# A change to a kernel

A Trainium2 kernel in raw Bass. Each change is traced through the code before it is run; then its result is given, and at the end why.

## The inputs

From the reference program:

~~~python
D_MODEL = 1024
BATCH = 1
SEQ = 512
DEPTH = 1
A_GROUPS = 4
A_GROUP_DIM = 128
A_WIDTH = A_GROUPS * A_GROUP_DIM
CHUNK = 128
N_HEADS = 4
HEAD_DIM = 128
B_WIDTH = N_HEADS * HEAD_DIM
KV_LATENT = 256
ROT_DIM = HEAD_DIM // 4
IDX_HEADS = 4
IDX_DIM = 64
IDX_ROT = IDX_DIM // 4
TOPK_MAX = 256
Q_BLOCK = 128
ROPE_THETA = 500000.0
N_BRANCHES = 2
PEER_HEADS = 8
PEER_KEY_DIM = 256
PEER_HALF = PEER_KEY_DIM // 2
N_KEYS = 128
N_EXPERTS = N_KEYS * N_KEYS
PEER_TOPK = 16
PEER_BLOCK = 128
EPS = 1e-6
SPLITS = (A_WIDTH, A_WIDTH, B_WIDTH, KV_LATENT, IDX_HEADS * IDX_DIM, IDX_DIM, IDX_HEADS, N_BRANCHES * D_MODEL)
IN_WIDTH = sum(SPLITS)
SPLIT_OFFSETS = tuple(int(o) for o in np.cumsum(SPLITS)[:-1])
D_MIX = D_MODEL
NEG = -1e30
FORCE = 1e6
F_FLOOR = 1e-30
NSA_HEADS = 8
NSA_KV_GROUPS = 2
NSA_HD = 64
CMP_LEN = 32
CMP_STRIDE = 16
CMP_HID = 256
SEL_BLOCK = 64
SEL_TOPK = 16
SEL_QBLOCK = 32
WINDOW = 512
WIN_QBLOCK = 128
HG_HEADS = 4
HG_DK = 128
HG_DV = 128
HG_CHUNK = 64
def setup_inputs(seed=0):
    out = dict(first_inputs(seed))
    for name, value in second_inputs(seed + 1).items():
        if name != "x":
            out[name + "_2"] = value
    return out
def setup_inputs(seed=0):
    import zlib
    import numpy as np
    out = dict(_drawn_inputs(seed))
    spreads = {}
    factors = {'norm1_g': 2.828,
     'v_norm_g': 7.087,
     'v_norm_b': 7.105,
     'kv_norm_g': 8.0,
     'q_norm_g': 8.0,
     'k_norm_g': 8.0,
     'norm2_g': 15.238,
     'ffn1_norm_2': 6.747,
     'mix_norm_2': 4.979,
     'cmp_pos_k_2': 200.0,
     'cmp_pos_v_2': 200.0,
     'hgrn_out_norm_2': 25.679,
     'ffn2_norm_2': 25.129,
     'final_norm_2': 21.615}
    for name, (base, spread) in spreads.items():
        noise = np.random.default_rng([zlib.crc32(name.encode()), seed]).standard_normal(out[name].shape)
        drawn = base * np.exp(spread * noise) if base else spread * noise
        out[name] = __import__('jax').numpy.asarray(drawn.astype(out[name].dtype))
    for name, factor in factors.items():
        out[name] = (out[name] * factor).astype(out[name].dtype)
    return out
~~~

## The kernel

This version passes the check below. Parts that the changes do not touch are left out, as marked.

~~~python
from contextlib import ExitStack
import concourse.bass as bass
from concourse import mybir
from concourse.alu_op_type import AluOpType as ALU
ACT = mybir.ActivationFunctionType
AX = mybir.AxisListType
F32 = mybir.dt.float32
F32R = mybir.dt.float32r
I32 = mybir.dt.int32
U32 = mybir.dt.uint32
P = 128
SEQ = 512
D = 1024
KC = D // P
EPS = 1e-6
D_FF = 2752
PANEL = KC * P
RING = 4
# ... lines 19 to 57 left out
def three_products(pe, out, w_high, w_low, x_high, x_low, first, last, skip=False):
    pe.matmul(out, w_high, x_high, start=first, stop=False, skip_group_check=skip)
    pe.matmul(out, w_high, x_low, start=False, stop=False, skip_group_check=skip)
    return pe.matmul(out, w_low, x_high, start=False, stop=last, skip_group_check=skip)
# ... lines 62 to 83 left out
        self.hT, self.hi, self.lo, self.ahead = hT, hi, lo, ahead
        self.gain, self.gain_landed, self.gain_count = gain
        self.high, self.split = self.sems = [c.sem(f"{name}_plain_high"), c.sem(f"{name}_plain_split")]
# ... lines 87 to 101 left out
class FirstPanel:
    def __init__(self, c, name, first, hi, lo, high, split):
        self.first, self.turn, self.hi, self.lo, self.high, self.split = first, first.loads, hi, lo, high, split
        self.begun, self.begun_low = self.sems = [c.sem(f"{name}_begun"), c.sem(f"{name}_begun_low")]
    def high_part(self, act):
        act.wait_ge(self.first.landed, 16 * self.turn)
        act.copy(self.hi[:, :PIECE], self.first.raw[:, :PIECE]).then_inc(self.begun, 1)
        act.copy(self.hi[:, PIECE:], self.first.raw[:, PIECE:]).then_inc(self.high, 1)
# ... lines 110 to 121 left out
class NormStage:
    def __init__(self, c, name, hT, gain, sum_ps, sq, xn, stat, rstd=None):
        self.hT, self.sum_ps, self.sq, self.xn = hT, sum_ps, sq, xn
        self.gain, self.gain_landed, self.gain_count = gain
        self.ones = c.sb(f"{name}_ones", [P, P])
        self.stat = stat
        self.rstd = stat[:, 0, :] if rstd is None else rstd
# ... lines 129 to 134 left out
    def gpsimd(self, pool):
        pool.memset(self.ones[:], 1.0).then_inc(self.ones_ready, 1)
    def scalar_squares(self, act):
        for k in range(KC):
            if k >= 2:
                act.wait_ge(self.sq_added, max(1, k - 2))
            act.activation(self.sq[:, k % 2, :], self.hT[:, k, :], ACT.Square).then_inc(self.sq_ready, 1)
    def scalar_root(self, act):
        act.wait_ge(self.mean_ready, 1)
        act.activation(self.stat[:, 1, :], self.stat[:, 0, :], ACT.Sqrt).then_inc(self.root_ready, 1)
# ... lines 145 to 151 left out
    def vector_inverse(self, dve):
        dve.wait_ge(self.sum_ready, 1)
        dve.tensor_scalar(self.stat[:, 0, :], self.sum_ps[:], 1.0 / D, EPS, ALU.mult, ALU.add
                          ).then_inc(self.mean_ready, 1)
        dve.wait_ge(self.root_ready, 1)
        dve.reciprocal(self.rstd, self.stat[:, 1, :]).then_inc(self.rstd_ready, 1)
        dve.wait_ge(self.rstd_ready, 1)
        self.wait_gain(dve)
    def tensor(self, pe):
        pe.wait_ge(self.ones_ready, 1)
        pe.wait_ge(self.sq_added, KC - 1)
        pe.matmul(self.sum_ps[:], self.ones[:], self.stat[:, 1, :], start=True, stop=True
# ... lines 164 to 168 left out
def ffn_stage(nc, first, name, hT, plain, up_w, down_w, norm_g, then_load=None, final=None, spare=None, then_plain=None):
    R = 3
    x_hi, x_lo = plain.hi, plain.lo
    n_up, n_hid = up_w.shape[0] - 1, up_w.shape[0] // 2
    n_all = n_up + n_hid
    H = D_FF % P
    LAST = n_hid - 1
    with ExitStack() as ctx:
        c = Chip(nc, ctx)
        raw = c.sb(f"{name}_raw", [P, R, PANEL])
        if spare is None:
# ... lines 180 to 183 left out
        g_hi = c.sb(f"{name}_g_hi", [P, n_hid, SEQ], F32R)
        g_lo = c.sb(f"{name}_g_lo", [P, n_hid, SEQ], F32R)
        scaled = c.sb(f"{name}_scaled", [P, 2, 2, SEQ])
        prod = c.sb(f"{name}_prod", [P, 2, SEQ])
        banks = [c.ps(f"{name}_bank{f}", [P, SEQ]) for f in range(KC)]
        u_ps = [banks[4:6], banks[6:8]]
        norm = NormStage(c, name, hT, norm_g, banks[0], scaled[:, 0], prod, c.sb(f"{name}_stat", [P, 2, SEQ]))
        landed = [c.sem(f"{name}_landed{s}") for s in range(R)]
        (high, split, used, gate_scaled, up_scaled, act_done, prod_done, hid_high, hid_split,
         y_done, evicted) = named = [c.sem(f"{name}_{x}") for x in (
             "high", "split", "used", "gate_scaled", "up_scaled", "act_done", "prod_done", "hid_high",
             "hid_split", "y_done", "evicted")]
# ... lines 196 to 198 left out
        if final is not None:
            last_gain, last_landed, last_count = final[0]
            ident = c.sb(f"{name}_ident", [P, P])
            small = c.sb(f"{name}_small", [P, 2, TILES])
            root_of_one = c.sb(f"{name}_root_of_one", [P, 1])
# ... lines 204 to 211 stand in the diff
                    "squared", "pool_added", "vector_added", "summed", "mean", "root", "inverse", "spread",
                    "spread_copied", "times_gain", "normed", "pool_normed", "stored", "const")]
            named = [*named, *final_sems]
        def raw_of(k):
            return raw[:, k % R, :] if k else first.raw[:]
        def loads_of(k):
            return sum(2 if i in (n_up - 1, n_all - 1) else 1 for i in range(1, k + 1) if i % R == k % R)
        def high_part(act, k):
# ... lines 220 to 223 left out
            act.copy(hi[:, k % R, :], raw_of(k)).then_inc(high, 1)
        def low_part(dve, k):
            dve.wait_ge(high, k + 1)
            if k == n_all - 1:
# ... lines 228 to 232 left out
        def ahead(j):
            return [k for k in range(2 * j + 2, 2 * j + 4) if k < n_all]
        with nc.Block(no_gpsimd_drain=then_plain is not None) as block:
            @block.sync
            def _(sp):
                SEMAPHORES.zero(sp)
                for k in range(1, n_all):
                    if k >= R:
                        sp.wait_ge(split, k - R + 1)
                    if k == n_up - 1:
                        both = raw[:, k % R, :].rearrange("p (c two h) -> p c two h", two=2, h=H)
                        for half in range(2):
                            src = up_w[k + half].rearrange("p (c two h) -> p c two h", two=2, h=H)[:, :, 0, :]
                            sp.dma_start(both[:, :, half, :], src).then_inc(landed[k % R], 16)
                    elif k == n_all - 1:
                        for half in range(2):
                            sp.dma_start(raw[half * H:(half + 1) * H, k % R, :], down_w(k - n_up)[:H]
                                         ).then_inc(landed[k % R], 16)
                    else:
                        src = up_w[k] if k < n_up else down_w(k - n_up)
                        sp.dma_start(raw[:, k % R, :], src).then_inc(landed[k % R], 16)
                if then_load is not None:
                    then_load(sp)
# ... lines 256 to 267 stand in the diff
                norm.gpsimd(pool)
                if final is not None:
                    pool.memset(ident[:], 0.0).then_inc(const, 1)
# ... lines 271 to 285 stand in the diff
                        then_plain.low_of_scaled(pool, f, spare_scaled[f])
            @block.scalar
            def _(act):
                panel0.high_part(act)
                plain.wait_gain(act)
# ... lines 291 to 298 left out
                for j in range(n_hid):
# ... lines 300 to 303 left out
                    rows = slice(0, H if j == LAST else P)
                    act.activation(scaled[rows, j % 2, 0, :], scaled[rows, j % 2, 0, :], ACT.Silu).then_inc(act_done, 1)
                    act.wait_ge(prod_done, j + 1)
                    if j == LAST:
                        act.copy(g_hi[H:, j, :], prod[rows, j % 2, :])
                    act.copy(g_hi[rows, j, :], prod[rows, j % 2, :]).then_inc(hid_high, 1)
                for k in range(2 * n_hid + 2, n_all):
                    high_part(act, k)
                if then_plain is not None:
                    then_plain.wait_gain(act)
                    for f in range(then_plain.ahead):
                        act.wait_ge(evicted, f + 1)
# ... lines 316 to 335 stand in the diff
                panel0.low_part(dve)
                for kc in range(plain.ahead, KC):
                    plain.low_part(dve, kc)
                    if kc == max(3, plain.ahead):
                        low_part(dve, 1)
# ... lines 341 to 344 left out
                for j in range(n_hid):
# ... lines 346 to 350 left out
                    gate_rows = slice(0, H if j == LAST else P)
                    up_rows, up_bank = (slice(H, P), u_ps[j % 2][0]) if j == LAST else (slice(0, P), u_ps[j % 2][1])
# ... lines 353 to 364 left out
                    dve.wait_ge(hid_high, j + 1)
                    if j == LAST:
                        dve.tensor_tensor(g_lo[H:, j, :], prod[gate_rows, j % 2, :], g_hi[gate_rows, j, :].bitcast(F32),
                                          ALU.subtract)
                    dve.tensor_tensor(g_lo[gate_rows, j, :], prod[gate_rows, j % 2, :],
# ... lines 370 to 392 stand in the diff
                    j = k // 2
                    if j >= 2:
                        pe.wait_ge(gate_scaled if k % 2 == 0 else up_scaled, j - 1)
                    if k:
                        pe.wait_ge(split, k + 1)
                    for kc in range(KC):
                        if k == 0:
                            panel0.wait_low(pe, kc)
                            if kc >= plain.ahead:
                                pe.wait_ge(plain.split, kc + 1)
                        cols = slice(kc * P, (kc + 1) * P)
# ... lines 404 to 414 stand in the diff
                for k in range(2, n_up):
                    up(k)
                for j in range(n_hid):
# ... lines 418 to 423 stand in the diff
                        cols = slice(f * P, (f + 1) * P)
                        if j == LAST:
                            pe.matmul(banks[f][:], hi[:, k % R, cols], g_hi[:, j, :], start=False, stop=False)
                            pe.matmul(banks[f][:], hi[:, k % R, cols], g_lo[:, j, :], start=False, stop=True
# ... lines 428 to 449 stand in the diff
        self.raw, self.hi, self.lo = raw, hi, lo
class PanelStream:
    def __init__(self, c, name, w, x_hi, x_lo, result, function, ring=None):
        self.w, self.x_hi, self.x_lo, self.result, self.n = w, x_hi, x_lo, result, w.shape[0]
        self.function = function
        if ring is None:
# ... lines 456 to 464 left out
        self.stored = [c.sem(f"{name}_stored{s}") for s in range(2)]
        self.high, self.split, self.product, self.active = (
            c.sem(f"{name}_{x}") for x in ("high", "split", "product", "active"))
        self.sems = [*self.landed, *self.stored, self.high, self.split, self.product, self.active]
    def take_banks(self, c, name):
        self.ps = [c.ps(f"{name}_ps{s}", [P, SEQ]) for s in range(2)]
    def start_store(self, sp):
        for s in self.stored:
            sp.sem_inc(s, 16)
    def load(self, sp, g, k, free=True):
# ... lines 475 to 478 left out
    def store(self, sp, g, k):
        sp.wait_ge(self.active, g * RING + k + 1 + 2)
        sp.dma_start(self.result[bass.ds(g * RING + k, 1)].rearrange("o p f -> p (o f)"), self.out[:, k % 2, :]
                     ).then_inc(self.stored[k % 2], 16)
# ... lines 483 to 487 left out
    def wait_stored(self, eng, n):
        for s in range(2):
            eng.wait_ge(self.stored[s], 16 + 16 * ((n + 1 - s) // 2))
# ... lines 491 to 507 left out
    def high_part(self, act, g, k):
# ... lines 509 to 511 left out
        act.copy(self.hi[:, s, :], self.raw[s]).then_inc(self.high, 1)
    def scalar(self, act, g, k, ends):
# ... lines 514 to 517 left out
        act.wait_ge(self.stored[s], g * (RING // 2 * 16) + 16 * (k // 2 + 1))
# ... lines 519 to 524 left out
    def tensor(self, pe, g, k, part=slice(0, KC)):
        s = k % RING
        if part.start == 0:
            pe.wait_ge(self.split, g * RING + (k + 1 + RING))
            pe.wait_ge(self.active, g * RING + (k + 1))
        for kc in range(part.start, part.stop):
            cols = slice(kc * P, (kc + 1) * P)
            last = three_products(pe, self.ps[k % 2][:], self.hi[:, s, cols], self.lo[:, s, cols],
                                  self.x_hi[:, kc, :], self.x_lo[:, kc, :], kc == 0, kc == KC - 1)
        if part.stop == KC:
            last.then_inc(self.product, 1)
class Attention:
    TURNED, WEIGHED, STORED = 2, 3, 4
    def __init__(self, c, name, units, ident, banks=2, pairs=False):
        self.pairs = pairs
        self.units, self.ident, self.banks = units, ident, banks
# ... lines 541 to 547 left out
        self.inverse = c.sb(f"{name}_inverse", [P, n])
        self.s_ps = [c.ps(f"{name}_s{i}", [P, SEQ]) for i in range(2)]
        self.t_ps = [c.ps(f"{name}_t{i}", [P, SEQ]) for i in range(banks)]
        self.o_ps = [c.ps(f"{name}_o{i}", [P, SEQ]) for i in range(2)]
        (self.scored, self.maxed, self.shifted, self.exped, self.turned, self.copied, self.weighted,
         self.inverted, self.gated, self.stored) = self.sems = [
            c.sem(f"{name}_{x}") for x in ("scored", "maxed", "shifted", "exped", "turned", "copied",
                                           "weighted", "inverted", "gated", "stored")]
        self.gated_units = 0
    def vector(self, dve, beside=None):
        n = len(self.units)
        for i in range(n + self.STORED):
            if i < n:
# ... lines 561 to 564 left out
                dve.tensor_tensor_reduce(out=self.biased[:, i % 2, :w], in0=self.s_ps[i % 2][:, :w], in1=u["bias"],
                                         scale=1.0, scalar=-3.0e38, op0=ALU.add, op1=ALU.max,
                                         accum_out=self.top[:, i:i + 1]).then_inc(self.maxed, 1)
                dve.wait_ge(self.maxed, i + 1)
                dve.tensor_scalar(self.shift[:, i:i + 1], self.top[:, i:i + 1], -u["scale"], None, ALU.mult
                                  ).then_inc(self.shifted, 1)
            if beside is not None:
                beside(i)
            if i >= self.STORED:
                j = i - self.STORED
                dve.wait_ge(self.exped, j + 1)
                u, inverse = self.units[j], self.inverse[:, j:j + 1]
                dve.reciprocal(inverse, self.total[:, j:j + 1]).then_inc(self.inverted, 1)
                dve.wait_ge(self.inverted, j + 1)
                if u["gate"] is not None:
                    self.gated_units += 1
                    dve.tensor_tensor(inverse, inverse, u["gate"], ALU.mult).then_inc(self.gated, 1)
# ... lines 582 to 584 left out
                if u["add"]:
                    dve.wait_ge(self.stored, j)
# ... lines 587 to 589 left out
                done.then_inc(self.stored, 1)
    def scalar(self, act, beside=None):
        n = len(self.units)
        for i in range(n + self.TURNED):
            if i >= self.TURNED:
# ... lines 595 to 599 left out
                act.copy(self.probsT[:, j % 2, :w], self.t_ps[j % self.banks][:, :w]).then_inc(self.copied, 1)
# ... lines 601 to 610 left out
    def tensor(self, pe, beside=None, between=None):
        n = len(self.units)
        for i in range(n + self.WEIGHED):
            if i < n and self.pairs and i % 2 == 0:
                if i >= 2:
                    pe.wait_ge(self.maxed, i)
                for u, bank in zip(self.units[i:i + 2], self.s_ps):
                    pe.matmul(bank[:, :u["width"]], u["q"], u["k"], start=True, stop=True).then_inc(self.scored, 1)
# ... lines 619 to 626 left out
            if self.TURNED <= i < n + self.TURNED:
                j = i - self.TURNED
                pe.wait_ge(self.exped, j + 1)
                if j >= self.banks:
                    pe.wait_ge(self.copied, j - self.banks + 1)
                for b in range(self.units[j]["width"] // P):
                    cols = slice(b * P, (b + 1) * P)
# ... lines 634 to 637 left out
            if i >= self.WEIGHED:
# ... lines 639 to 641 left out
                if j >= 2:
                    pe.wait_ge(self.stored, j - 1)
# ... lines 644 to 648 left out
def norm_and_project(nc, first, name, hT, x_hi, x_lo, gain, w, dst, plain, then_load=None, x_landed=None, ring=None,
                     lent=None):
    n = w.shape[0]
    R, BANKS = RING, 6
    with ExitStack() as ctx:
# ... lines 654 to 663 left out
        norm = NormStage(c, name, hT, gain, c.ps(f"{name}_sum", [P, SEQ]), c.sb(f"{name}_sq", [P, 2, SEQ]),
                         c.sb(f"{name}_xn", [P, 2, SEQ]), c.sb(f"{name}_stat", [P, 2, SEQ]))
        landed = [c.sem(f"{name}_landed{s}") for s in range(R)]
        high, split, product, taken = named = [c.sem(f"{name}_{x}") for x in ("high", "split", "product", "taken")]
# ... lines 668 to 671 left out
        def high_part(act, k):
# ... lines 673 to 676 left out
            act.copy(hi[k % R], raw_of(k)).then_inc(high, 1)
# ... lines 678 to 681 left out
        with nc.Block() as block:
# ... lines 683 to 701 left out
            def _(act):
# ... lines 703 to 715 left out
                for k in range(n):
                    if k + 5 < n:
                        high_part(act, k + 5)
                    if k < KC:
                        act.wait_ge(norm.xn_ready, k + 1)
                        act.copy(x_hi[:, k, :], norm.xn[:, k % 2, :]).then_inc(norm.x_high, 1)
# ... lines 722 to 757 left out
            def _(pe):
                for k in range(n):
# ... lines 760 to 763 left out
                    for kc in range(KC):
# ... lines 765 to 768 left out
                        cols = slice(kc * P, (kc + 1) * P)
# ... lines 770 to 775 left out
def project_onto(nc, first, name, x_hi, x_lo, w, hT, then_load, plain):
    n, R, BANKS = w.shape[0], RING, 4
    with ExitStack() as ctx:
        c = Chip(nc, ctx)
        raw = c.sb(f"{name}_raw", [P, R, PANEL])
        hi = c.sb(f"{name}_hi", [P, R, PANEL], F32R)
        lo = c.sb(f"{name}_lo", [P, R, PANEL], F32R)
        ps = [c.ps(f"{name}_ps{i}", [P, SEQ]) for i in range(BANKS)]
        landed = [c.sem(f"{name}_landed{s}") for s in range(R)]
        high, split, product, taken = named = [c.sem(f"{name}_{x}") for x in ("high", "split", "product", "taken")]
# ... lines 786 to 788 left out
        with nc.Block() as block:
# ... lines 790 to 798 left out
            def _(act):
# ... lines 800 to 804 left out
                for k in range(1, n):
# ... lines 806 to 808 left out
                    act.copy(hi[:, k % R, :], raw_of(k)).then_inc(high, 1)
# ... lines 810 to 830 left out
            def _(pe):
                for k in range(n):
# ... lines 833 to 836 left out
                    for kc in range(KC):
                        if k == 0:
                            panel0.wait_low(pe, kc)
                        cols = slice(kc * P, (kc + 1) * P)
# ... lines 841 to 848 left out
IDX_DIM = 64
TILES = SEQ // P
# ... lines 851 to 882 left out
class Gates:
    def __init__(self, c, first, w, x_hi, x_lo, out, result):
        self.first, self.turn = first, first.loads + 1
        self.w, self.x_hi, self.x_lo, self.out, self.result, self.n = w, x_hi, x_lo, out, result, w.shape[0]
        self.raw = c.sb("gs_raw", [P, 2, PANEL])
        self.hi = c.sb("gs_hi", [P, 2, PANEL], F32R)
        self.lo = c.sb("gs_lo", [P, 2, PANEL], F32R)
        self.landed = [c.sem(f"gs_landed{s}") for s in range(2)]
        self.high, self.split, self.product, self.evicted = named = [c.sem(f"gs_{x}") for x in (
# ... lines 892 to 902 left out
    def high_part(self, act, k):
# ... lines 904 to 909 left out
        act.copy(self.hi[:, k % 2, :], self.raw_of(k)).then_inc(self.high, 1)
# ... lines 911 to 914 left out
    def part(self, pe, ps, k, kc):
# ... lines 916 to 919 left out
        cols = slice(kc * P, (kc + 1) * P)
        last = three_products(pe, ps[k % 2][:], self.hi[:, k % 2, cols], self.lo[:, k % 2, cols],
                              self.x_hi[:, kc, :], self.x_lo[:, kc, :], kc == 0, kc == KC - 1)
        if kc == KC - 1:
            last.then_inc(self.product, 1)
    def evict(self, act, ps, stored, k):
        act.wait_ge(self.product, k + 1)
        if k >= 2:
            act.wait_ge(stored[k % 2], 16 * (k // 2))
        act.copy(self.out[:, k % 2, :], ps[k % 2][:]).then_inc(self.evicted, 1)
# ... lines 930 to 932 left out
def prepare_and_select(nc, smalls, gs, gs_stored, proj, kT, vv, wi, ident, select, ya_hi, ya_lo):
    with ExitStack() as ctx:
        c = Chip(nc, ctx)
        ones = c.sb("m1_ones", [P, P])
# ... lines 937 to 955 left out
        banks = [c.ps(f"m1_bank{i}", [P, SEQ]) for i in range(4)]
        gs_ps = [c.ps(f"gs_ps{i}", [P, SEQ]) for i in range(2)]
        job_banks = [c.ps(f"m1_job{i}", [P, SEQ]) for i in range(2)]
        S = {x: c.sem(f"m1_{x}") for x in (
            "const", "masked", "gelu", "vt", "ln_var", "ln_sd", "vnorm", "seq", "sq", "job", "took", "ms", "root", "rstd",
            "half", "angle", "sines", "normed", "off", "centred", "gated", "low", "z", "relu", "added", "causal", "scored", "copied")}
        small, job, took, seq = smalls.landed, S["job"], S["took"], S["seq"]
# ... lines 963 to 973 left out
        def bank(x):
            return job_banks[NUM[x] % 2]
        with nc.Block() as block:
# ... lines 977 to 1023 left out
            def _(act):
# ... lines 1025 to 1035 left out
                def square(i, tile):
                    act.activation(sq[:, i, :], tile, ACT.Square).then_inc(S["sq"], 1)
# ... lines 1038 to 1095 left out
            def _(dve):
# ... lines 1097 to 1117 left out
                def normed(x, tile, gain):
# ... lines 1119 to 1182 left out
                dve.tensor_scalar(ms[:, :TILES], bank("sums")[:, :TILES], 1.0 / KV_LATENT, EPS, ALU.mult, ALU.add
                                  ).then_inc(seq, 1)
                done[0] += 1
                dve.tensor_scalar(ms[:, TILES:N_FIRST], bank("sums")[:, TILES:N_FIRST], 1.0 / P, EPS, ALU.mult, ALU.add
                                  ).then_inc(S["ms"], 1)
# ... lines 1188 to 1257 left out
            def _(pe):
# ... lines 1259 to 1274 left out
                def sums(out, squares):
# ... lines 1276 to 1280 left out
                def spread(x):
# ... lines 1282 to 1290 left out
                def logits(n):
# ... lines 1292 to 1294 left out
                    half = slice(IDX_DIM * (h % 2), IDX_DIM * (h % 2 + 1))
# ... lines 1296 to 1392 left out
def attend_selected(nc, proj, kT, vv, select, ident, yb_hi, yb_lo, then_load):
    with ExitStack() as ctx:
# ... lines 1395 to 1403 left out
        banks = [c.ps(f"yb_turn{i}", [P, SEQ]) for i in range(2)]
        turned, high, low = named = [c.sem(f"yb_{x}") for x in ("turned", "high", "low")]
        TURN_AT = {N_HEADS * t + 8: t for t in range(TILES - 1)}
        LAST = TILES - 1
# ... lines 1408 to 1456 left out
def merge_and_project(nc, first, w_merge, gates, w_o, hT, then_load, ya_hi, ya_lo, yb_hi, yb_lo, m_hi, m_lo, plain):
    n_all, R, G, BANKS = 2 * KC, RING, 3, 4
    POOL_LOWS = KC + 2
    with ExitStack() as ctx:
        c = Chip(nc, ctx)
        raw = c.sb("mg_raw", [P, R, PANEL])
        hi = c.sb("mg_hi", [P, R, PANEL], F32R)
        lo = c.sb("mg_lo", [P, R, PANEL], F32R)
# ... lines 1465 to 1470 left out
        S = {x: c.sem(f"mg_{x}") for x in ("high", "split0", "early_split", "pool_split", "late_split", "product", "gated", "a", "b",
                                           "merged", "m_high", "m_split", "taken")}
# ... lines 1473 to 1485 left out
        with nc.Block() as block:
# ... lines 1487 to 1559 left out
            def _(pe):
                for n in range(KC):
# ... lines 1562 to 1565 left out
                    for out, y_hi, y_lo, at in ((pa[n % 2], ya_hi, ya_lo, 0), (pb[n % 2], yb_hi, yb_lo, 4)):
                        for i in range(4):
                            if n == 0:
                                panel0.wait_low(pe, at + i)
                            cols = slice((at + i) * P, (at + i + 1) * P)
# ... lines 1571 to 1573 left out
                for f in range(KC):
# ... lines 1575 to 1578 left out
                    for kc in range(KC):
                        if f == 0:
                            pe.wait_ge(S["m_split"], kc + 1)
                        cols = slice(kc * P, (kc + 1) * P)
# ... lines 1583 to 1586 left out
def first_mixer(nc, first, gains, x_landed, hT, x_hi, x_lo, s_hi, s_lo, d, then_plain):
    with ExitStack() as ctx:
        ya_hi, ya_lo, yb_hi, yb_lo = s_hi[:, :4, :], s_lo[:, :4, :], s_hi[:, 4:, :], s_lo[:, 4:, :]
        with ExitStack() as inner:
# ... lines 1591 to 1596 left out
            ident = c.sb("m1_ident", [P, P])
# ... lines 1598 to 1621 left out
PEER_HEADS = 8
N_KEYS = 128
PEER_TOPK = 16
# ... lines 1625 to 1627 left out
def route_tokens(nc, stream, units, qT, keys, keys_landed, iota, packed, chosen, parted):
    with ExitStack() as ctx:
        c = Chip(nc, ctx)
        ident = c.sb("rt_ident", [P, P])
# ... lines 1632 to 1640 left out
        half = c.sb("rt_half", [P, 2, PEER_HEADS, PEER_TOPK], U32)
# ... lines 1642 to 1648 left out
        banks = [c.ps(f"rt_bank{i}", [P, SEQ]) for i in range(4)]
# ... lines 1650 to 1653 left out
        S = {x: c.sem(f"rt_{x}") for x in ("const", "scored", "copied", "searched", "seq", "shifted",
                                           "exped", "resulted", "turned", "stored", "listed")}
# ... lines 1656 to 1822 left out
        banks = [c.ps(f"br_bank{i}", [P, 4, N_KEYS]) for i in range(4)]
        stream.take_banks(c, "bs")
        S = {x: c.sem(f"br_{x}") for x in ("picked", "hots", "product", "taken", "stored0", "stored1")}
        stored = [S["stored0"], S["stored1"]]
# ... lines 1827 to 1862 left out
                pe.sem_inc(S["product"], 2)
# ... lines 1864 to 1916 left out
        self.g_hi = c.sb("cb_g_hi", [P, RING, DENSE], F32R)
        self.g_lo = c.sb("cb_g_lo", [P, RING, DENSE], F32R)
# ... lines 1919 to 1941 left out
def combine_experts(nc, stream, ahead, hT, hidden, routing, chosen, parted, table, gathered, down_w, then_load, then_plain):
    J = RING
    n_panels = hidden.shape[0]
    pairs_of = n_panels // (2 * J)
    with ExitStack() as ctx:
        c = Chip(nc, ctx)
        b_raw, b_hi, b_lo = stream.raw, stream.hi, stream.lo
        unit, route, prod, g_hi, g_lo = ahead.unit, ahead.route, ahead.prod, ahead.g_hi, ahead.g_lo
# ... lines 1950 to 1962 left out
        b_high, b_split, prod_done, hid_high, hid_split, used, y_done = named = [
            c.sem(f"cb_{x}") for x in ("b_high", "b_split", "prod_done", "hid_high", "hid_split", "used", "y_done")]
        AHEAD, BATCH = 6, 8
# ... lines 1966 to 2162 left out
NSA_HD = 64
CMP_LEN = 32
CMP_STRIDE = 16
CMP_HID = 256
CMP_BLOCKS = (SEQ - CMP_LEN) // CMP_STRIDE + 1
HG_HEADS = 4
# ... lines 2169 to 2179 left out
def project_and_compress(nc, first, gain, hT, plain, d, proj, hg, f, qp, rstd, vsel, vwin, gates, o_tok, ident, far):
    scale = float(NSA_HD) ** -0.5
    NB = CMP_BLOCKS
    BOTH = NSA_GROUPS * NB
    SLOT, HALF = P // 4, P // 2
    R = 3
# ... lines 2186 to 2199 left out
        hi = c.sb("p_hi", [P, R, PANEL], F32R)
        lo = c.sb("p_lo", [P, R, PANEL], F32R)
# ... lines 2202 to 2221 left out
        norm = NormStage(c, "p2", hT, gain, o_ps, o_tok[:, 0:2], None, o_tok[:, 2:4], rstd[:])
        S = {x: c.sem(f"cp_{x}") for x in (
            "high", "split", "product", "taken",
            "w", "hturned", "hidden", "const", "scaling", "biases", "turned", "copied", "gates", "gated", "blocks",
            "part_used", "hid", "gelu", "kc", "kcopied", "scored", "seq", "shifted", "exped", "weights", "pturned", "pcopied",
            "out", "stored", "zeros", "lb", "lb_shift", "lb_exp", "sig", "nsig", "silu", "f", "key", "query")}
# ... lines 2228 to 2286 left out
                    pool.tensor_scalar(cbias[:, h], away[:], slope_of(h), None, ALU.mult).then_inc(S["const"], 1)
# ... lines 2288 to 2519 left out
                    dve.tensor_copy(o_tok[:, t, :], o_ps[:]).then_inc(S["stored"], 1)
# ... lines 2521 to 2609 left out
def attend_and_recur(nc, first, att, c, w_hg, then_load, proj, hg, f, qp, rstd, ident, out_norm, o_tok, x_hi, x_lo):
    HT = HG_HEADS * TILES // 2
    n_units = len(att.units)
    R, N_LAST = 2, len(HG_LAST)
    raw = c.sb("hp_raw", [P, R, PANEL])
    hi = c.sb("hp_hi", [P, R, PANEL], F32R)
    lo = c.sb("hp_lo", [P, R, PANEL], F32R)
# ... lines 2617 to 2629 left out
    squares, root, inverse = (c.sb(f"hg_{x}", [P, TILES * HG_HEADS]) for x in ("squares", "root", "inverse"))
    ps = [c.ps(f"hg_ps{i}", [P, SEQ]) for i in range(2)]
    S = {x: c.sem(f"hg_{x}") for x in (
        "high", "split0", "split", "product", "taken", "gate", "gain", "zeros", "masks", "v_turned", "v_copied", "paired", "same", "scored", "doubled", "keys_doubled", "masked",
        "k_turned", "k_copied", "added", "state", "whole", "squared", "mean", "root", "inverse", "normed",
        "y_turned", "y", "y_high", "y_low", "o_turned", "o_high", "o_low")}
# ... lines 2636 to 2645 left out
    BANK_OF_K, BANK_OF_WRITE, BANK_OF_TILE, BANK_OF_O = (0, 1, 0), (0, 1, 1), (1, 0, 0, 1), (0, 1, 0, 1)
# ... lines 2647 to 2659 left out
        half = x.shape[1] // 2
# ... lines 2661 to 2841 left out
            def square(t):
                act.wait_ge(S["whole"], t + 1)
                bank = ps[BANK_OF_TILE[t]]
                for h in range(HG_HEADS):
                    act.activation(dump[:, t * HG_HEADS + h], bank[:, h * P:(h + 1) * P], ACT.Square,
                                   accum_out=squares[:, t * HG_HEADS + h:t * HG_HEADS + h + 1])
                act.copy(y_tok[:, t, :], bank[:]).then_inc(S["squared"], 1)
# ... lines 2849 to 2968 left out
                    dve.tensor_scalar(root[:], squares[:], 1.0 / P, EPS, ALU.mult, ALU.add).then_inc(S["mean"], 1)
# ... lines 2970 to 3141 left out
~~~

## The check

Each version is built for the chip and then run in the instruction-level simulator with its race detector on. The run must end, and the outputs must be finite and agree with the reference within bounds. A version can fail by a data race, a semaphore race, a deadlock, NaN or inf, wrong values, a read of memory that it has not written, or a refusal by the build. The simulator fills memory that was never written with NaN and refuses most reads of bytes that still belong to an earlier tile.

## Change 1, to the kernel above

~~~diff
--- before.py
+++ after.py
@@ -204,8 +204,11 @@
             by_pool = scaled[:].rearrange("p a b s -> p (a b) s")
             by_vector = raw[:, :2, :].rearrange("p k (a s) -> p (k a) s", s=SEQ)
             squares = [by_pool[:, f, :] for f in range(4)] + [by_vector[:, f, :] for f in range(4)]
-            sums, spread, spread_pool = banks[0][:, :TILES], banks[1], banks[2]
+            sums, spreads, pool_spreads = banks[0][:, :TILES], (banks[1], banks[3]), (banks[2], banks[4])
             POOL_NORMED = (KC - 2, KC - 1)
+            VECTOR_NORMED = KC - len(POOL_NORMED)
+            HALF = SEQ // 2
+            SUMS_AFTER = 3
             (squared, pool_added, vector_added, summed, mean, root, inverse, spread_done, spread_copied, times_gain,
              normed, pool_normed, stored, const) = final_sems = [
                 c.sem(f"{name}_{x}") for x in (
@@ -256,12 +259,14 @@
                 if then_plain is not None:
                     sp.wait_ge(then_plain.split, then_plain.ahead)
                 if final is not None:
-                    for f in (0, 1, 2, 3, 6, 4, 5, 7):
-                        if f in POOL_NORMED:
-                            sp.wait_ge(pool_normed, f - POOL_NORMED[0] + 1)
-                        else:
-                            sp.wait_ge(normed, f + 1)
-                        sp.dma_start(final[1][:, f, :], hT[:, f, :]).then_inc(stored, 16)
+                    for half in range(2):
+                        tokens = slice(half * HALF, (half + 1) * HALF)
+                        for f in (0, 2, 4, 6):
+                            if f in POOL_NORMED:
+                                sp.wait_ge(pool_normed, 2 * half + 2)
+                            else:
+                                sp.wait_ge(normed, VECTOR_NORMED * half + f + 2)
+                            sp.dma_start(final[1][:, f:f + 2, tokens], hT[:, f:f + 2, tokens]).then_inc(stored, 16)
                     sp.wait_ge(stored, 16 * KC)
             @block.gpsimd
             def _(pool):
@@ -271,15 +276,21 @@
                     pool.wait_ge(const, 1)
                     pool.affine_select(out=ident[:], in_=ident[:], compare_op=ALU.not_equal, fill=1.0, base=0,
                                        pattern=[[-1, P]], channel_multiplier=1).then_inc(const, 1)
-                    for f in range(1, 4):
-                        pool.wait_ge(squared, f + 1)
-                        if f > 1:
-                            pool.wait_ge(pool_added, f - 1)
-                        pool.tensor_tensor(squares[0], squares[0], squares[f], ALU.add).then_inc(pool_added, 1)
-                    pool.wait_ge(spread_copied, 1)
-                    for i, f in enumerate(POOL_NORMED):
-                        pool.wait_ge(times_gain, i + 1)
-                        pool.tensor_tensor(hT[:, f, :], hT[:, f, :], squares[1], ALU.mult).then_inc(pool_normed, 1)
+                    for half in range(2):
+                        tokens = slice(half * HALF, (half + 1) * HALF)
+                        for f in range(1, 4):
+                            pool.wait_ge(squared, KC * half + f + 1)
+                            if f > 1:
+                                pool.wait_ge(pool_added, 3 * half + f - 1)
+                            pool.tensor_tensor(squares[0][:, tokens], squares[0][:, tokens], squares[f][:, tokens],
+                                               ALU.add).then_inc(pool_added, 1)
+                    for half in range(2):
+                        tokens = slice(half * HALF, (half + 1) * HALF)
+                        pool.wait_ge(spread_copied, half + 1)
+                        for i, f in enumerate(POOL_NORMED):
+                            pool.wait_ge(times_gain, 2 * half + i + 1)
+                            pool.tensor_tensor(hT[:, f, tokens], hT[:, f, tokens], squares[1][:, tokens], ALU.mult
+                                               ).then_inc(pool_normed, 1)
                 if then_plain is not None:
                     then_plain.wait_gain(pool)
                     for f in range(then_plain.ahead):
@@ -316,20 +327,39 @@
                         then_plain.scaled_part(act, f, spare_scaled[f])
                         then_plain.high_part(act, f)
                 if final is not None:
+                    def square(half, f):
+                        tokens = slice(half * HALF, (half + 1) * HALF)
+                        act.wait_ge(evicted, KC * half + f + 1)
+                        if f == 4:
+                            act.wait_ge(split, n_all)
+                        act.activation(squares[f][:, tokens], hT[:, f, tokens], ACT.Square).then_inc(squared, 1)
+                    def scale(half):
+                        tokens = slice(half * HALF, (half + 1) * HALF)
+                        act.wait_ge(squared, KC * half + KC)
+                        for f in POOL_NORMED:
+                            act.mul(hT[:, f, tokens], hT[:, f, tokens], last_gain[:, f:f + 1]).then_inc(times_gain, 1)
+                    def take_root(half):
+                        act.wait_ge(mean, half + 1)
+                        at = slice(2 * half, 2 * half + 2)
+                        act.activation(small[:, 1, at], small[:, 0, at], ACT.Sqrt).then_inc(root, 1)
+                    def copy_spread(half):
+                        tokens = slice(half * HALF, (half + 1) * HALF)
+                        act.wait_ge(spread_done, 2 * half + 2)
+                        act.copy(squares[1][:, tokens], pool_spreads[half][:, tokens]).then_inc(spread_copied, 1)
                     act.activation(root_of_one[:], norm.ones[:, 0:1], ACT.Sqrt)
                     for f in range(KC):
-                        act.wait_ge(evicted, f + 1)
-                        if f == 4:
-                            act.wait_ge(split, n_all)
-                        act.activation(squares[f], hT[:, f, :], ACT.Square).then_inc(squared, 1)
+                        square(0, f)
+                    for f in range(SUMS_AFTER + 2):
+                        square(1, f)
+                    take_root(0)
+                    for f in range(SUMS_AFTER + 2, KC):
+                        square(1, f)
                     act.wait_ge(last_landed, last_count)
-                    act.wait_ge(squared, KC)
-                    for f in POOL_NORMED:
-                        act.mul(hT[:, f, :], hT[:, f, :], last_gain[:, f:f + 1]).then_inc(times_gain, 1)
-                    act.wait_ge(mean, 1)
-                    act.activation(small[:, 1, :], small[:, 0, :], ACT.Sqrt).then_inc(root, 1)
-                    act.wait_ge(spread_done, 2)
-                    act.copy(squares[1], spread_pool[:]).then_inc(spread_copied, 1)
+                    scale(0)
+                    copy_spread(0)
+                    scale(1)
+                    take_root(1)
+                    copy_spread(1)
             @block.vector
             def _(dve):
                 norm.wait_gain(dve)
@@ -370,23 +400,55 @@
                                       g_hi[gate_rows, j, :].bitcast(F32), ALU.subtract).then_inc(hid_split, 1)
                 for k in range(2 * n_hid + 2, n_all):
                     low_part(dve, k)
-                for f in range(KC):
-                    dve.wait_ge(y_done, f + 1)
-                    dve.tensor_tensor(hT[:, f, :], hT[:, f, :], banks[f][:], ALU.add).then_inc(evicted, 1)
-                if final is not None:
-                    for f in (4, 6):
-                        dve.wait_ge(squared, f + 2)
-                        dve.tensor_tensor(squares[f], squares[f], squares[f + 1], ALU.add).then_inc(vector_added, 1)
-                    dve.wait_ge(summed, 3)
-                    dve.tensor_scalar(small[:, 0, :], sums, 1.0 / D, EPS, ALU.mult, ALU.add).then_inc(mean, 1)
-                    dve.wait_ge(root, 1)
-                    dve.reciprocal(small[:, 0, :], small[:, 1, :]).then_inc(inverse, 1)
+                if final is None:
+                    for f in range(KC):
+                        dve.wait_ge(y_done, f + 1)
+                        dve.tensor_tensor(hT[:, f, :], hT[:, f, :], banks[f][:], ALU.add).then_inc(evicted, 1)
+                else:
+                    def evict(half, f):
+                        tokens = slice(half * HALF, (half + 1) * HALF)
+                        dve.wait_ge(y_done, KC * half + f + 1)
+                        dve.tensor_tensor(hT[:, f, tokens], hT[:, f, tokens], banks[f][:, tokens], ALU.add
+                                          ).then_inc(evicted, 1)
+                    def add_squares(half, f):
+                        tokens = slice(half * HALF, (half + 1) * HALF)
+                        dve.wait_ge(squared, KC * half + f + 2)
+                        dve.tensor_tensor(squares[f][:, tokens], squares[f][:, tokens], squares[f + 1][:, tokens], ALU.add
+                                          ).then_inc(vector_added, 1)
+                    def take_mean(half):
+                        at = slice(2 * half, 2 * half + 2)
+                        dve.wait_ge(summed, 3 * half + 3)
+                        dve.tensor_scalar(small[:, 0, at], sums[:, at], 1.0 / D, EPS, ALU.mult, ALU.add).then_inc(mean, 1)
+                    def invert(half):
+                        at = slice(2 * half, 2 * half + 2)
+                        dve.wait_ge(root, half + 1)
+                        dve.reciprocal(small[:, 0, at], small[:, 1, at]).then_inc(inverse, 1)
+                    def normalize(half, part):
+                        tokens = slice(half * HALF, (half + 1) * HALF)
+                        dve.wait_ge(spread_done, 2 * half + 1)
+                        for f in part:
+                            dve.scalar_tensor_tensor(hT[:, f, tokens], hT[:, f, tokens], last_gain[:, f:f + 1],
+                                                     spreads[half][:, tokens], ALU.mult, ALU.mult).then_inc(normed, 1)
+                    for f in range(KC):
+                        evict(0, f)
+                    for f in range(KC):
+                        if f == SUMS_AFTER + 1:
+                            take_mean(0)
+                        evict(1, f)
+                        if f < 2:
+                            add_squares(0, 4 + 2 * f)
+                        if f == SUMS_AFTER + 2:
+                            invert(0)
+                        if f == KC - 2:
+                            add_squares(1, 4)
+                    add_squares(1, 6)
                     dve.wait_ge(last_landed, last_count)
-                    dve.wait_ge(evicted, KC)
-                    dve.wait_ge(spread_done, 1)
-                    for f in range(KC - len(POOL_NORMED)):
-                        dve.scalar_tensor_tensor(hT[:, f, :], hT[:, f, :], last_gain[:, f:f + 1], spread[:],
-                                                 ALU.mult, ALU.mult).then_inc(normed, 1)
+                    dve.wait_ge(evicted, 2 * KC)
+                    normalize(0, range(4))
+                    take_mean(1)
+                    invert(1)
+                    normalize(0, range(4, VECTOR_NORMED))
+                    normalize(1, range(VECTOR_NORMED))
             @block.tensor
             def _(pe):
                 def up(k):
@@ -404,11 +466,42 @@
                         last = three_products(pe, u_ps[j % 2][k % 2][:], hi[:, k % R, cols], lo[:, k % R, cols],
                                               x_hi[:, kc, :], x_lo[:, kc, :], kc == 0, kc == KC - 1)
                     last.then_inc(used, 1)
-                def sum_squares(x, first, last):
-                    for t in range(TILES):
-                        product = pe.matmul(sums[:, t:t + 1], x[:, t * P:(t + 1) * P], norm.ones[:, 0:1],
-                                            start=first and t == 0, stop=last, skip_group_check=True)
-                    product.then_inc(summed, 1)
+                def sum_squares(half):
+                    for n, f in enumerate((0, 4, 6)):
+                        if n == 0:
+                            pe.wait_ge(pool_added, 3 * half + 3)
+                        else:
+                            pe.wait_ge(vector_added, 2 * half + n)
+                        for t in (2 * half, 2 * half + 1):
+                            product = pe.matmul(sums[:, t:t + 1], squares[f][:, t * P:(t + 1) * P], norm.ones[:, 0:1],
+                                                start=n == 0 and t == 2 * half, stop=n == 2, skip_group_check=True)
+                        product.then_inc(summed, 1)
+                def spread_roots(half):
+                    pe.wait_ge(inverse, half + 1)
+                    pe.wait_ge(const, 2)
+                    pe.wait_ge(evicted, KC + 5)
+                    for bank in (spreads[half], pool_spreads[half]):
+                        for t in (2 * half, 2 * half + 1):
+                            last = pe.matmul(bank[:, t * P:(t + 1) * P], small[:, 0, t:t + 1].broadcast_to([P, P]),
+                                             ident[:], start=True, stop=True, skip_group_check=True)
+                        last.then_inc(spread_done, 1)
+                def last_panels(half):
+                    tokens = slice(half * HALF, (half + 1) * HALF)
+                    for f in range(KC):
+                        cols = slice(f * P, (f + 1) * P)
+                        if half:
+                            pe.wait_ge(evicted, f + 1)
+                        k, j = n_all - 2, LAST - 1
+                        three_products(pe, banks[f][:, tokens], hi[:, k % R, cols], lo[:, k % R, cols],
+                                       g_hi[:, j, tokens], g_lo[:, j, tokens], False, False, skip=True)
+                        k, j = n_all - 1, LAST
+                        pe.matmul(banks[f][:, tokens], hi[:, k % R, cols], g_hi[:, j, tokens], start=False, stop=False,
+                                  skip_group_check=True)
+                        pe.matmul(banks[f][:, tokens], hi[:, k % R, cols], g_lo[:, j, tokens], start=False, stop=True,
+                                  skip_group_check=True).then_inc(y_done, 1)
+                        if half and f == SUMS_AFTER:
+                            pe.wait_ge(evicted, KC + 1)
+                            sum_squares(0)
                 up(0)
                 up(1)
                 norm.tensor(pe)
@@ -418,6 +511,8 @@
                     k = n_up + j
                     pe.wait_ge(split, k + 1)
                     pe.wait_ge(hid_split, j + 1)
+                    if final is not None and j >= LAST - 1:
+                        continue
                     for f in range(KC):
                         if j == 0 and f in (4, 6):
                             pe.wait_ge(up_scaled, n_hid - 1 if f == 4 else n_hid)
@@ -428,22 +523,16 @@
                                       ).then_inc(y_done, 1)
                             continue
                         last = three_products(pe, banks[f][:], hi[:, k % R, cols], lo[:, k % R, cols],
-                                              g_hi[:, j, :], g_lo[:, j, :], j == 0, False)
+                                              g_hi[:, j, :], g_lo[:, j, :], j == 0, False,
+                                              skip=final is not None)
                     if j < LAST:
                         last.then_inc(used, 1)
                 if final is not None:
-                    pe.wait_ge(pool_added, 3)
-                    sum_squares(squares[0], True, False)
-                    for f in (4, 6):
-                        pe.wait_ge(vector_added, f // 2 - 1)
-                        sum_squares(squares[f], False, f == 6)
-                    pe.wait_ge(inverse, 1)
-                    pe.wait_ge(const, 2)
-                    for bank in (spread, spread_pool):
-                        for t in range(TILES):
-                            last = pe.matmul(bank[:, t * P:(t + 1) * P], small[:, 0, t:t + 1].broadcast_to([P, P]),
-                                             ident[:], start=True, stop=True)
-                        last.then_inc(spread_done, 1)
+                    last_panels(0)
+                    last_panels(1)
+                    spread_roots(0)
+                    sum_squares(1)
+                    spread_roots(1)
     SEMAPHORES.end_stage([*landed, *named, *norm.sems])
 class Ring:
     def __init__(self, raw, hi, lo):
~~~

### Trace

**Step 1. Hunks in order.**
- Setup: `spreads` = banks 1, 3; `pool_spreads` = banks 2, 4; adds `VECTOR_NORMED` = 6, `HALF` = 256, `SUMS_AFTER` = 3.
- SP: eight stores of two chunks by half the tokens; waits on `normed`, `pool_normed`; `stored`.
- Pool: square adds and final multiplies split by halves; `pool_added` to 6, `pool_normed` to 4.
- ACT: `square`, `scale`, `take_root`, `copy_spread` by halves; `squared` to 16, `times_gain` to 4.
- DVE: `evict`, `add_squares`, `take_mean`, `invert`, `normalize` by halves; `evicted` to 16.
- PE: `sum_squares`, `spread_roots`, `last_panels`; `y_done` to 16.
- PE main loop: `continue` for the last two j, `skip` on the groups, new tail order.

**Step 2. Does the `continue` starve a wait on `used`?** `if final is not None and j >= LAST - 1: continue` drops the `used` increment of panel n_all-2. With 44 up panels in `up_w` (2752 / 128 = 21.5, twice), n_up = 43, n_hid = 22, n_all = 65. Remaining increments are 43 + 20 = 63. The ring has R = 3, so panel 64 overwrites the slot of panel 61, which is the 62nd panel used; 63 is enough. The wait itself, inside `high_part`, is left out. Panels 63 and 64 stay in slots 0 and 1, and no later panel overwrites them. The `split` and `hid_split` waits stand before the `continue`, so both panels and g slices are ready for `last_panels`.

**Step 3. PSUM accumulation by halves.** Are the bits right when `last_panels` adds? j = 0..19 wrote all 512 columns with start only at j = 0. `last_panels(0)` adds j = 20 and 21 to columns 0:256 with start False, `last_panels(1)` to 256:512. No start falls between in banks 1 to 7. In bank 0, `sum_squares(0)` starts after `pe.wait_ge(evicted, KC + 1)`, that is 9, `evict(1, 0)`. By the Trainium skill's PSUM page a start clears the whole bank's bits but not its data, so it must not fall before bank 0's second half is complete; it does not. Each token range gets every product once: three for j = 20, two for the doubled-row panel.

**Step 4. Bank conflicts between PE and DVE.** The first trip, `last_panels(1)` f = 0, waits `evicted` 1, so DVE has left bank 0's first half; f = 7 waits 8. `evict(1, f)` waits `y_done` 9 + f, after PE's last write to that bank's second half. `evict(0, f)` waits f + 1. Every pair is closed by a semaphore.

**Step 5. sums.** `sum_squares(0)` writes bank 0 columns 0 and 1: start at t = 0, then t = 1 finds its bit clear and overwrites; n = 1, 2 add. `summed` reaches 3. `take_mean(0)` waits 3 and reads bank 0. Could `sum_squares(1)` collide with this read? It follows `spread_roots(0)`, which waits `inverse` 1, itself after `root` and `mean`; ordered. Its start at t = 2 clears bits of columns 0, 1, already consumed. `take_mean(1)` waits 6.

**Step 6. Deadlock, first half.** DVE: evict(0, 0..7); evict(1, 0) needs `y_done` 9; add_squares(0, 4) needs `squared` 6; evict(1, 1) needs 10; add_squares(0, 6) needs `squared` 8. ACT supplies 8 from `evicted` 8 and `split` n_all, which precedes the evictions on DVE. Then evict(1, 2), (1, 3) need `y_done` 12. PE after f = 3 has given 12, waits `evicted` 9, `pool_added` 3 (from `squared` 4), `vector_added` 1 and 2. No cycle: those need only `y_done` 10. At f = 4 DVE waits `summed` 3, supplied. evict(1, 4) follows.

**Step 7. Deadlock, middle.** ACT does square(1, 0..4), the last on `evicted` 13 = evict(1, 4), then `take_root(0)` on `mean` 1. DVE evict(1, 5), then `invert(0)` on `root` 1: supplied. evict(1, 6), then add_squares(1, 4) on `squared` 14 = square(1, 5), which needs `evicted` 14 only. evict(1, 7), add_squares(1, 6) on 16: supplied.

**Step 8. Deadlock, end.** PE `spread_roots(0)`: `inverse` 1, `const` 2, `evicted` 13. DVE normalize(0, 0..3) on `spread_done` 1, then `summed` 6: PE's `sum_squares(1)` needs `pool_added` 6, `vector_added` 3 and 4, all already reachable. ACT: scale(0), copy_spread(0) on `spread_done` 2, scale(1), take_root(1) on `mean` 2, feeding `invert(1)`, then `spread_roots(1)`, giving `spread_done` 3 and 4. The chain ends.

**Step 9. Spread banks.** Are banks 1 to 4 free when written? `evicted` 13 includes evict(1, 4), so both halves of banks 0 to 4 are read. DVE may still evict banks 5 to 7, elsewhere. Half 1 goes to banks 3 and 4 while DVE may still read bank 1, so that reader meets no PE write. Two starts in one bank only clear bits; the first tile's data stays.

**Step 10. SBUF reuse.** `copy_spread(0)` overwrites `squares[1][:, 0:256]`; Pool's read of it ended before `pool_added` 3, which leads through sums and `inverse` to `spread_done` 2. Half 1 goes the same way through `pool_added` 6. Pool's half-1 sums touch columns 256:512 only, disjoint from PE's half-0 read of `squares[0]`. Pool's own chain waits are 1, 2, then `3 * half + f - 1` = 4, 5: right. `squares[4]` to `squares[7]` lie in `raw`, guarded by `split` n_all at f = 4.

`scale(0)` writes chunks 6 and 7, columns 0:256, after `squared` 8; `scale(1)` after 16. DVE normalizes chunks 0 to 5 only. normalize(0) overwrites squared input, but `spread_done` 1 implies every half-0 square. normalize(1) waits 3, implying all of half 1. `evicted` 16 covers DVE's own earlier writes. `small[:, 0, 0:2]` and `[2:4]` are disjoint between halves, so `take_mean(1)` does not touch what PE read.

**Step 11. Pool and stores.** Pool waits `spread_copied` 1, `times_gain` 1, 2; then 2 and 3, 4. ACT increments `times_gain` before `spread_copied` in each half, scale(1) preceding copy_spread(1). SP: `normed` order is chunks 0..5 of half 0 (1..6), then half 1 (7..12); waits are 2, 4, 6 and 8, 10, 12, and `pool_normed` 2 and 4. Eight stores of 16 give 128 = `16 * KC`. One shared `stored` is read only at its full total, so partial counts cannot mislead.

**Step 12. Legality and names.** DVE operations have at most one PSUM input each; Pool touches SBUF only; the new tail matmuls write at most 256 columns in one bank. The bank names `spread` and `spread_pool` appear nowhere else in the printed final code of `ffn_stage`. `skip` exists in `three_products`. Slices of `squares[f]` and `sums` are ordinary access patterns. A stop on half a bank is covered by `skip_group_check` on every later matmul there.

**Step 13. Weighing.** No fault was found. The riskiest access is `sum_squares(0)` starting in bank 0 amid `last_panels(1)`, closed by `pe.wait_ge(evicted, KC + 1)`. The forecast is a pass, with slight doubt over the left-out `used` wait.

Verdict before the run: it passes the check (chance of passing: 86 in 100).

### Result

The version passed the check. It also gave the right result on a Trainium2 chip.

## Why change 1 passed

A near version failed with a data race:

~~~text
PsumBankConflict: PSUM bank conflict (core 0): PE WRITE(ffn2_bank0) and the earlier DVE READ(ffn2_bank0) both use PSUM bank 0, partitions 0-31, and nothing orders them: the earlier instruction is DVE instruction #3357 and engine PE is only synchronized with DVE instructions through #3356.
Prior Instruction I-19982 : DVE TensorTensor wait:S[ffn2_y_done]>=1 out=[dt.float32@hT_set:[[4096, 128], [1, 256]]] in=[dt.float32@hT_set:[[4096, 128], [1, 256]], dt.float32@ffn2_bank0_set:[[512, 128], [1, 256]]] op=AluOpType.add  update:S[ffn2_evicted]++1
[cut]
~~~

From that version to this one (the hunks that bear on the fault; 2 others are left out):

~~~diff
--- before.py
+++ after.py
@@ -205,5 +205,5 @@
             by_vector = raw[:, :2, :].rearrange("p k (a s) -> p (k a) s", s=SEQ)
             squares = [by_pool[:, f, :] for f in range(4)] + [by_vector[:, f, :] for f in range(4)]
-            sums, spread, spread_pool = banks[0][:, :TILES], banks[1], banks[2]
+            sums, spreads, pool_spreads = banks[0][:, :TILES], (banks[1], banks[3]), (banks[2], banks[4])
             POOL_NORMED = (KC - 2, KC - 1)
             VECTOR_NORMED = KC - len(POOL_NORMED)
@@ -480,5 +480,6 @@
                     pe.wait_ge(inverse, half + 1)
                     pe.wait_ge(const, 2)
-                    for bank in (spread, spread_pool):
+                    pe.wait_ge(evicted, KC + 5)
+                    for bank in (spreads[half], pool_spreads[half]):
                         for t in (2 * half, 2 * half + 1):
                             last = pe.matmul(bank[:, t * P:(t + 1) * P], small[:, 0, t:t + 1].broadcast_to([P, P]),
@@ -489,4 +490,6 @@
                     for f in range(KC):
                         cols = slice(f * P, (f + 1) * P)
+                        if half:
+                            pe.wait_ge(evicted, f + 1)
                         k, j = n_all - 2, LAST - 1
                         three_products(pe, banks[f][:, tokens], hi[:, k % R, cols], lo[:, k % R, cols],
@@ -498,4 +501,5 @@
                                   skip_group_check=True).then_inc(y_done, 1)
                         if half and f == SUMS_AFTER:
+                            pe.wait_ge(evicted, KC + 1)
                             sum_squares(0)
                 up(0)
~~~

Splitting the residual add into token halves makes DVE read a bank while PE still has its other half to write. After `last_panels(0)`, PE returns to bank 0 for columns 256:512, while `evict(0, 0)` may still be reading columns 0:256. Disjoint columns do not help: the Trainium skill's PSUM page says two engines collide on a bank and quadrant whatever the address. `if half: pe.wait_ge(evicted, f + 1)` closes this for each bank.

The near version lacked that line. Its message names the DVE add waiting `ffn2_y_done` >= 1 and reading 256 columns of `ffn2_bank0`, which is `evict(0, 0)`. The PE write is not named; it is likely the first product of `last_panels(1)` at f = 0. PE was synchronized only through #3356, one short of #3357.

The same edit added `pe.wait_ge(evicted, KC + 1)` before `sum_squares(0)`, whose first matmul otherwise waits only `pool_added` 3, which does not cover `evict(1, 0)`. It also gave the second half its own spread banks 3 and 4, so PE need not write bank 1 while DVE reads it, and added `pe.wait_ge(evicted, KC + 5)`. What each of these prevents alone is not run.

The trace in hindsight. Step 4 decided it: `last_panels(1)` at f = 0 waits `evicted` 1, the pair the near version left open. From f = 4 on the new wait only repeats what `sum_squares(0)` has already awaited, since `vector_added` 1 follows every `evict(0, f)` on DVE. Steps 3, 5 and 9 close the sums and the spread banks. Step 13 ranks `sum_squares(0)` riskiest; the near run stopped at the pair of step 4.

Step 9 allows for an eviction of bank 5 that is already over, since `inverse` 1 comes after `evict(1, 5)` on DVE; only banks 6 and 7 can still be read there. Recounted: 43 + 20 = 63 `used` increments against 62 needed; `normed` waits 2, 4, 6, 8, 10, 12; stores 8 × 16 = 128.

Step 2 rested on the unprinted `up_w` shape and on the wait left out of `high_part`; step 12 partly guessed at the group check. The pass settles both doubts for this version.

To carry over. When PSUM eviction is split into column halves of one bank, check that the matrix engine waits for the reader of the first half before writing the second, because PSUM conflicts go by bank and quadrant, not by column.
